# A change to a kernel

A Trainium2 kernel in Tile. Each change is traced through the code before it is run; then its result is given, and at the end why.

## The inputs

From the reference program:

~~~python
D_MODEL = 2048
BATCH = 1
SEQ = 256
DEPTH = 1
DEC_BATCH = 8
DEC_SEQ = 4
PAST_LEN = 2048
PAGE_SIZE = 128
N_META = 16
D_FF = 256 * ((8 * D_MODEL // 3 + 255) // 256)
W_POOL = D_MODEL // 2
W_SSM = D_MODEL // 2
POOL_WINDOWS = (2, 4, 8, 16)
N_POOL_GROUPS = len(POOL_WINDOWS)
POOL_GW = W_POOL // N_POOL_GROUPS
POOL_HIST = max(POOL_WINDOWS) - 1
SSM_GS = 16
N_SSM_GROUPS = W_SSM // SSM_GS
SSM_STATE = 64
W_IN = W_POOL + W_SSM + 2 * D_MODEL
RMS_EPS = 1e-6
kernel_name = "gated_pool_s5_macaron_decoder_step"
~~~

The reference program's inputs, by name, type and shape:

~~~text
x_prompt: float32 [1, 256, 2048]
x_sample: float32 [8, 4, 2048]
state_pool: float32 [1, 8, 15, 1024]
state_ssm_re: float32 [1, 8, 64, 64]
state_ssm_im: float32 [1, 8, 64, 64]
meta_tokens: float32 [16, 2048]
norm_ffn1: float32 [1, 2048]
ffn1_w_gate: float32 [1, 2048, 5632]
ffn1_w_up: float32 [1, 2048, 5632]
ffn1_w_down: float32 [1, 5632, 2048]
norm_mix: float32 [1, 2048]
w_in: float32 [1, 2048, 6144]
b_gate: float32 [1, 4096]
pool_w: float32 [1, 4, 256, 256]
pool_scale: float32 [1, 1024]
ssm_lambda_re: float32 [1, 64, 64]
ssm_lambda_im: float32 [1, 64, 64]
ssm_log_dt: float32 [1, 64]
ssm_b_re: float32 [1, 64, 64, 16]
ssm_b_im: float32 [1, 64, 64, 16]
ssm_c_re: float32 [1, 64, 16, 64]
ssm_c_im: float32 [1, 64, 16, 64]
ssm_d: float32 [1, 1024]
glu_w: float32 [1, 1024, 1024]
glu_b: float32 [1, 1024]
w_branch_a: float32 [1, 1024, 2048]
w_branch_b: float32 [1, 1024, 2048]
w_out: float32 [1, 2048, 2048]
norm_ffn2: float32 [1, 2048]
ffn2_w_gate: float32 [1, 2048, 5632]
ffn2_w_up: float32 [1, 2048, 5632]
ffn2_w_down: float32 [1, 5632, 2048]
final_norm: float32 [2048]
~~~

## The kernel

This version passes the check below. Parts that the changes do not touch are left out, as marked.

~~~python
import math
from contextlib import ExitStack
import concourse.bass as bass
import concourse.tile as tile
from concourse import mybir
from concourse.masks import make_identity
from concourse._compat import with_exitstack
F32 = mybir.dt.float32
F32R = mybir.dt.float32r
I32 = mybir.dt.int32
AF = mybir.ActivationFunctionType
ALU = mybir.AluOpType
PSUM = bass.MemoryType.PSUM
DRAM = bass.MemoryType.DRAM
P = 128
D = 2048
KD = D // P
DFF = 5632
NF = DFF // P
NMETA = 16
NPR = 256
NB = 8
NS = 4
NT = NMETA + NPR + NB * NS
NL = NT - NMETA
S0 = NMETA + NPR
EPS = 1e-6
FC = 4
KC = 4
AHEAD = 2
RAW = 4
SETRATE = 1.0
MIXRATE = 2.2
WP = 1024
KW = WP // P
HIST = 15
WINDOWS = (2, 4, 8, 16)
NJ = 32
JB = 2
NA = S0 // 16
NTV = 16 + NA
PAUSE = 2
BUFS = 6
KUFS = 6
MAGIC = 12582912.0
RSQRT_BITS = 1597463007.0 - 2147483648.0
TOK = [(0, 128), (128, 128), (256, 48)]
VROWS = {"norm_ffn1": (0, 16), "norm_mix": (16, 16), "norm_ffn2": (32, 16), "final_norm": (48, 16),
         "b_gate": (64, 32), "pool_scale": (96, 8), "ssm_d": (104, 8), "glu_b": (112, 8)}
def host_consts():
    import numpy as np
# ... lines 52 to 61 left out
    for b in range(NB):
        s[b, S0 + b * NS] = s[NB + b, S0 + b * NS] = 1.0
    return {"consts": c, "starts": s}
class Ctx:
    pass
def nm(g, s):
    g.uid += 1
    return f"{s}_{g.uid}"
def weight_order():
    def cols(name, c0, kd):
        return [(name, k0, KC, c0) for k0 in range(0, kd, KC)]
    def ffn_order(i):
        out = []
        down = lambda c: [(f"ffn{i}_w_down", c * FC, FC, q * 256) for q in range(8)]
        for p in range(NF // 2):
            out += cols(f"ffn{i}_w_gate", p * 256, KD) + cols(f"ffn{i}_w_up", p * 256, KD)
            if p >= 3 and p % 2 == 1:
                out += down((p - 3) // 2)
        return out + down(NF // FC - 1)
    out = ffn_order(1)
    for p in range(KW // 2):
        out += cols("w_in", WP + p * 256, KD)
    for p in range(KW // 2):
        out += cols("w_in", p * 256, KD)
    out += [("pool_w", 0, 4, 0), ("pool_w", 4, 4, 0)]
    for p in range(KD // 2):
        out += cols("w_in", 2 * WP + p * 256, KD) + cols("w_branch_a", p * 256, KW)
    for p in range(KD // 2):
        out += cols("w_in", 2 * WP + D + p * 256, KD)
    for p in range(KW // 2):
        out += cols("glu_w", p * 256, KW)
    for p in range(KD // 2):
        out += cols("w_branch_b", p * 256, KW)
    for p in range(KD // 2):
        out += cols("w_out", p * 256, KD)
    return out + ffn_order(2)
class Weights:
    def __init__(self, g, pool):
        self.g, self.pool = g, pool
        self.order = weight_order()
        self.raw, self.parts = {}, {}
        self.loaded = self.cut = self.used = 0
    def load(self):
        if self.loaded >= len(self.order):
            return
        g, i = self.g, self.loaded
        name, k0, kk, c0 = self.order[i]
        if name == "pool_w":
            src = g.I[name][0].rearrange("g (k p) c -> p (g k) c", p=P)[:, k0:k0 + kk]
        else:
            src = g.I[name][0][k0 * P:(k0 + kk) * P, c0:c0 + 256].rearrange("(k p) c -> p k c", p=P)
        self.raw[i] = self.pool.tile([P, KC, 256], F32, tag="raw", name=nm(g, "raw"), bufs=RAW)
        g.nc.sync.dma_start(self.raw[i], src)
        self.loaded += 1
    def split(self):
        if self.cut >= len(self.order):
            return
        g, nc, i = self.g, self.g.nc, self.cut
        raw = self.raw.pop(i)
        hi = self.pool.tile([P, KC, 256], F32R, tag="whi", name=nm(g, "whi"), bufs=AHEAD + 1)
        nc.scalar.copy(hi, raw)
        lo = self.pool.tile([P, KC, 256], F32R, tag="wlo", name=nm(g, "wlo"), bufs=AHEAD + 1)
        nc.vector.tensor_tensor(lo, raw, hi.bitcast(F32), ALU.subtract)
        self.parts[i] = hi, lo
        self.cut += 1
    def take(self, *key):
        i = self.used
        assert self.order[i] == key, (self.order[i], key)
        while self.cut < min(i + 1 + AHEAD, len(self.order)):
            if self.loaded <= self.cut:
                self.load()
            self.split()
        while self.loaded < min(self.cut + RAW, len(self.order)):
            self.load()
        self.used += 1
        return self.parts.pop(i)
def setup(ctx, tc, I):
    g = Ctx()
    nc = tc.nc
    g.tc, g.nc, g.I = tc, nc, I
    g.uid = 0
    g.side, g.rate, g.owed, g.post, g.paused = None, 0, 0.0, [], False
    g.dram = ctx.enter_context(tc.tile_pool(name="dram", bufs=1, space=DRAM))
    g.const = ctx.enter_context(tc.tile_pool(name="const", bufs=1))
    g.w = Weights(g, ctx.enter_context(tc.tile_pool(name="wpool", bufs=2)))
    g.act = ctx.enter_context(tc.tile_pool(name="act", bufs=1))
    g.parts = {"X": (g.act, 2 * KD)}
    g.psum = ctx.enter_context(tc.tile_pool(name="psum", bufs=5, space=PSUM))
    g.psaux = ctx.enter_context(tc.tile_pool(name="psaux", bufs=3, space=PSUM))
    g.ident = g.const.tile([P, P], F32, name="ident")
    make_identity(nc, g.ident)
    g.ones = g.const.tile([P, P], F32, name="ones")
    nc.vector.memset(g.ones, 1.0)
    g.vec = g.const.tile([P, 120], F32, name="vec")
    g.hc = g.const.tile([P, NT + NTV + 2], F32, name="hc")
    g.isc = g.dram.tile([32, JB, NT], F32R, name="isc")
    return g
def load_vectors(g, pool):
    nc, I = g.nc, g.I
    vr = pool.tile([P, P], F32, name="vr")
    for name, (r0, n) in VROWS.items():
        src = I[name] if name == "final_norm" else I[name][0]
        nc.scalar.dma_start(vr[r0:r0 + n], src.rearrange("(k p) -> k p", p=P))
    ps = bank(g, "vt", aux=True)
    nc.tensor.transpose(ps[:, :120], vr[:120], g.ident[:120, :120])
    nc.vector.tensor_copy(g.vec, ps[:, :120])
    nc.gpsimd.dma_start(g.hc, I["consts"])
def vcol(g, name, i):
    c = VROWS[name][0] + i
    return g.vec[:, c:c + 1]
def step(g):
    post, g.post = g.post, []
    for f in post:
        f()
    g.owed += g.rate
    while g.owed >= 1.0:
        g.owed -= 1.0
        got = next(g.side, None) if g.side is not None else None
        if got is None:
            g.side = None
        if got == PAUSE:
            g.rate, g.owed, g.paused = 0, 0.0, True
def flush(g):
    post, g.post = g.post, []
    for f in post:
        f()
def drain(g):
    while g.side is not None:
        if next(g.side, None) is None:
            g.side = None
def mm3(g, ps, wh, wl, x, start, stop):
    mm = g.nc.tensor.matmul
    mm(ps, wh, x[0], start=start, stop=False)
    mm(ps, wh, x[1], start=False, stop=False)
    mm(ps, wl, x[0], start=False, stop=stop)
def bank(g, name, aux=False):
    return (g.psaux if aux else g.psum).tile([P, 512], F32, tag="ps", name=nm(g, name))
def part(g, which, n):
    pool, bufs = g.parts[which]
    return pool.tile([P, NT], F32R, tag=which, name=nm(g, which), bufs=bufs)[:, :n]
def split(g, src, n, which, scale=None):
    nc = g.nc
    hi, lo = part(g, which, n), part(g, which, n)
    if scale is None:
        nc.scalar.copy(hi, src)
        nc.vector.tensor_tensor(lo, src, hi.bitcast(F32), ALU.subtract)
    else:
        nc.scalar.activation(hi, src, AF.Copy, scale=scale)
        nc.vector.scalar_tensor_tensor(lo, src, scale, hi.bitcast(F32), ALU.mult, ALU.subtract)
    return hi, lo
class Norm:
    def __init__(self, g, gain, n, which):
        self.g, self.gain, self.n, self.which = g, gain, n, which
        self.x = []
        self.acc = None
        self.r = None
    def add(self, m, xt, add=None):
        self.x.append(split(self.g, xt, self.n, self.which, vcol(self.g, self.gain, m)))
        self.square(m, xt, add)
    def square(self, m, xt, add=None):
        g, n, nc = self.g, self.n, self.g.nc
        if m == 0:
            self.acc = g.act.tile([P, NT], F32, tag="acc", name=nm(g, "acc"))[:, :n]
            nc.scalar.activation(self.acc, xt, AF.Square)
        else:
            sq = g.act.tile([P, NT], F32, tag="sq", name=nm(g, "sq"), bufs=2)[:, :n]
            nc.scalar.activation(sq, xt, AF.Square)
            (add or nc.vector.tensor_tensor)(self.acc, self.acc, sq, ALU.add)
    def toks(self):
        return [(0, P), (P, P), (self.n - P, P)]
    def inverse(self):
        g, nc = self.g, self.g.nc
        ps = bank(g, "ss", aux=True)
        for i, (t0, tn) in enumerate(self.toks()):
            nc.tensor.matmul(ps[:, 2 * i:2 * i + 2], self.acc[:, t0:t0 + tn], g.ones[:, :2], start=True, stop=True)
        y = g.act.tile([P, 3], F32, tag="rt", name=nm(g, "rt"))
        rsqrt(g, y, ps[:, 0:6:2], [P, 3])
        dg = g.act.tile([P, 3, P], F32, tag="dg", name=nm(g, "dg"))
        nc.vector.tensor_tensor(dg, g.ident.unsqueeze(1).to_broadcast([P, 3, P]),
                                y.unsqueeze(2).to_broadcast([P, 3, P]), ALU.mult)
        pr = bank(g, "rb", aux=True)
        for i, (t0, tn) in enumerate(self.toks()):
            nc.tensor.matmul(pr[:, t0:t0 + tn], g.ones, dg[:, i], start=True, stop=True)
        return pr[:, :self.n]
    def finish(self):
        self.r = self.g.act.tile([P, NT], F32, tag="rs_y", name=nm(self.g, "rs_y"), bufs=1)[:, :self.n]
        self.g.nc.vector.tensor_copy(self.r, self.inverse())
    def scaled(self, xts, pool):
        g, n, nc = self.g, self.n, self.g.nc
        pr = self.inverse()
        for m, xt in enumerate(xts):
            xn = pool.tile([P, NT], F32, tag="gs", name=nm(g, "xn"), bufs=2)[:, :n]
            nc.vector.scalar_tensor_tensor(xn, xt, vcol(g, self.gain, m), pr, ALU.mult, ALU.mult)
            self.x.append(split(g, xn, n, self.which))
def rsqrt(g, y, src, shape):
    V = g.nc.vector
    v, t = (g.act.tile(shape, F32, tag=f"rv{i}", name=nm(g, "rv")) for i in range(2))
    q = g.act.tile(shape, I32, tag="rq", name=nm(g, "rq"))
    V.tensor_scalar(v, src, 1.0 / D, EPS, ALU.mult, ALU.add)
    V.tensor_scalar(q, v.bitcast(I32), -0.5, RSQRT_BITS, ALU.mult, ALU.add)
    V.tensor_scalar(v, v, 0.5, None, ALU.mult)
    cur = q.bitcast(F32)
    for _ in range(3):
        V.tensor_tensor(t, cur, cur, ALU.mult)
        V.tensor_tensor(t, t, v, ALU.mult)
        V.scalar_tensor_tensor(y, t, 1.5, cur, ALU.subtract, ALU.mult)
        cur = y
def load_x(g, tp, norm):
    nc, I = g.nc, g.I
    xp = I["x_prompt"][0]
    xs = I["x_sample"].rearrange("b s d -> (b s) d")
    Q = KC * P
    tks = []
    def fetch(c):
        cs = slice(c * Q, (c + 1) * Q)
        tk = [tp.tile([P, Q], F32, tag=f"tok{i}", name=nm(g, "tok"), bufs=2) for i in range(3)]
        nc.sync.dma_start(tk[0][0:NMETA], I["meta_tokens"][:, cs])
        nc.sync.dma_start(tk[0][NMETA:P], xp[0:P - NMETA, cs])
        nc.sync.dma_start(tk[1], xp[P - NMETA:2 * P - NMETA, cs])
        nc.sync.dma_start(tk[2][0:NMETA], xp[2 * P - NMETA:NPR, cs])
        nc.sync.dma_start(tk[2][NMETA:48], xs[:, cs])
        tks.append(tk)
    def turn(c):
        for f in range(KC):
            m = c * KC + f
            ps = bank(g, "tx", aux=True)
            for i, (t0, tn) in enumerate(TOK):
                nc.tensor.transpose(ps[:, t0:t0 + tn], tks[c][i][:tn, f * P:(f + 1) * P], g.ident[:tn, :tn])
            norm.add(m, ps[:, :NT], nc.gpsimd.tensor_tensor)
            nc.vector.tensor_copy(g.x[m], ps[:, :NT])
    return fetch, turn
def proj(g, name, c0, xs, n, kd, before=None):
    ps = [bank(g, "pj")[:, :n] for _ in range(2)]
    for k0 in range(0, kd, KC):
        if before is not None:
            before(k0 // KC)
        wh, wl = g.w.take(name, k0, KC, c0)
        for kk in range(KC):
            k = k0 + kk
            for f in range(2):
                fs = slice(f * P, (f + 1) * P)
                mm3(g, ps[f], wh[:, kk, fs], wl[:, kk, fs], xs[k], k == 0, k == kd - 1)
        step(g)
    return ps
def ffn(g, pool, norm, i, hpart, done, before=None):
    nc, n = g.nc, norm.n
    h = []
    nchunk = NF // FC
    def gate_up(p):
        gs = []
        pg = proj(g, f"ffn{i}_w_gate", p * 256, norm.x, n, KD, before if p == 0 else None)
        def gated():
            if norm.r is None:
                norm.finish()
            for ps in pg:
                t = pool.tile([P, NT], F32, tag="gs", name=nm(g, "gs"), bufs=2)[:, :n]
                nc.vector.tensor_tensor(t, ps, norm.r, ALU.mult)
                nc.scalar.activation(t, t, AF.Silu)
                gs.append(t)
        g.post.append(gated)
        pu = proj(g, f"ffn{i}_w_up", p * 256, norm.x, n, KD)
        def upped():
            for f, ps in enumerate(pu):
                us = pool.tile([P, NT], F32, tag="us", name=nm(g, "us"), bufs=2)[:, :n]
                nc.vector.tensor_tensor(us, ps, norm.r, ALU.mult)
                nc.vector.tensor_tensor(us, us, gs[f], ALU.mult)
                h.append(split(g, us, n, hpart))
        g.post.append(upped)
    def added(m, ps):
        xm = g.x[m][:, NT - n:]
        nc.vector.scalar_tensor_tensor(xm, ps, 0.5, xm, ALU.mult, ALU.add)
    def down(c):
        for q in range(8):
            wh, wl = g.w.take(f"ffn{i}_w_down", c * FC, FC, q * 256)
            for dd in range(2):
                ds_ = slice(dd * P, (dd + 1) * P)
# ... lines 338 to 340 left out
                def out(m=q * 2 + dd, ps=ps):
                    added(m, ps)
                    if c == nchunk - 1:
                        done(m)
                if dd == 0:
                    first = out
            step(g)
            g.post += [first, out]
    for p in range(NF // 2):
        gate_up(p)
        if p >= 3 and p % 2 == 1:
            down((p - 3) // 2)
    down(nchunk - 1)
def dexp(g, pool, dst, src):
    nc = g.nc
    shape = [P, NJ]
    a, n, q, rd = (pool.tile(shape, F32, tag=f"ex{i}", name=nm(g, "ex")) for i in range(4))
    ni = pool.tile(shape, I32, tag="exi", name=nm(g, "exi"))
    nc.vector.tensor_scalar(a, src, -100.0, 89.0, ALU.max, ALU.min)
    nc.vector.tensor_scalar(n, a, 1.4426950408889634, MAGIC, ALU.mult, ALU.add)
    nc.vector.tensor_scalar(n, n, MAGIC, -127.0, ALU.subtract, ALU.max)
    nc.vector.scalar_tensor_tensor(rd, n, -0.693359375, a, ALU.mult, ALU.add)
    nc.vector.scalar_tensor_tensor(rd, n, 2.12194440e-4, rd, ALU.mult, ALU.add)
# ... lines 364 to 370 left out
def ssm_setup(g):
    nc, I, tc = g.nc, g.I, g.tc
    V = nc.vector
    tt, ts_, stt = V.tensor_tensor, V.tensor_scalar, V.scalar_tensor_tensor
    C = g.const
    g.rdec = C.tile([P, NJ], F32, name="rdec")
    g.clhs = [C.tile([P, NJ, 32], F32, name=f"clhs{i}") for i in range(3)]
    g.esc = [g.dram.tile([P, 3, JB, NT], F32, name=f"esc{b}") for b in range(NJ // JB)]
    g.bsc = [g.dram.tile([P, 3 * JB, P], F32R, name=f"bsc{b}") for b in range(NJ // JB)]
    tv = g.hc[:, NT:NT + NTV]
    with ExitStack() as cs_:
        sp = cs_.enter_context(tc.tile_pool(name="ssmset", bufs=1))
        T = lambda name, shape, **k: sp.tile(shape, F32, name=nm(g, name), tag=name, **k)
# ... lines 384 to 390 left out
        ps = bank(g, "pt", aux=True)
# ... lines 392 to 400 left out
        ts_(f, th, 1.0 / (2 * math.pi), MAGIC, ALU.mult, ALU.add)
        ts_(f, f, MAGIC, None, ALU.subtract)
        for c in (-6.28125, -1.934051513671875e-3, -1.2556659146019e-06):
            stt(th, f, c, th, ALU.mult, ALU.add)
        ts_(f, th, 1.0 / (2 * math.pi), None, ALU.mult)
        ts_(fh, f, 1.5 * 2.0 ** 11, 1.5 * 2.0 ** 11, ALU.add, ALU.subtract)
        tt(f, f, fh, ALU.subtract)
        lbr, lbi, cr, ci, dn, t0 = (T(f"l{i}", [P, NJ]) for i in range(6))
        nr = T("nr", [P, NJ])
        yield 1
        c1 = ExitStack()
        sp = c1.enter_context(tc.tile_pool(name="ssmtab", bufs=1))
        T = lambda name, shape, **k: sp.tile(shape, F32, name=nm(g, name), tag=name, **k)
        Tr, Ti = T("Tr", [P, NJ, NTV]), T("Ti", [P, NJ, NTV])
        HJ = NJ // 2
        for hf in range(2):
# ... lines 417 to 420 left out
            tt(u, fh[:, js].unsqueeze(2).to_broadcast(sh), tvb, ALU.mult)
            ts_(v, u, MAGIC, MAGIC, ALU.add, ALU.subtract)
            tt(u, u, v, ALU.subtract)
            tt(v, f[:, js].unsqueeze(2).to_broadcast(sh), tvb, ALU.mult)
            tt(u, u, v, ALU.add)
            yield 1
            ts_(n4, u, 4.0, MAGIC, ALU.mult, ALU.add)
            ts_(n4, n4, MAGIC, None, ALU.subtract)
            stt(u, n4, -0.25, u, ALU.mult, ALU.add)
            ts_(u, u, 2 * math.pi, None, ALU.mult)
# ... lines 431 to 442 left out
            a_, b_ = y2, v
            stt(b_, n4, -1.0, n4, ALU.mult, ALU.min)
            ts_(a_, b_, 1.0, None, ALU.add)
            stt(b_, b_, 2.0, n4, ALU.add, ALU.mult)
            tr, ti = Tr[:, js], Ti[:, js]
            tt(tr, c_, a_, ALU.mult)
            tt(n4, u, b_, ALU.mult)
            tt(tr, tr, n4, ALU.subtract)
            yield 1
            tt(ti, u, a_, ALU.mult)
# ... lines 453 to 456 left out
        for b in range(NJ // JB):
# ... lines 458 to 460 left out
            er, es, ed = ee[:, 0], ee[:, 1], ee[:, 2]
            for e, x0, y0, x1, y1, op in ((er, Tr, Tr, Ti, Ti, ALU.subtract), (e0, Tr, Ti, Ti, Tr, ALU.add)):
                for jj in range(JB):
                    j = b * JB + jj
                    lo3 = lambda t: t[:, j, 0:16].unsqueeze(1).to_broadcast(s3)
                    hi3 = lambda t: t[:, j, 16:NTV].unsqueeze(2).to_broadcast(s3)
                    f3 = lambda t: t[:, jj, :S0].rearrange("p (a b) -> p a b", b=16)
                    tt(f3(e), hi3(x0), lo3(y0), ALU.mult)
                    tt(f3(t2), hi3(x1), lo3(y1), ALU.mult)
                    yield 1
                tt(e[:, :, :S0], e[:, :, :S0], t2[:, :, :S0], op)
                yield 1
            tt(es[:, :, :S0], er[:, :, :S0], e0[:, :, :S0], ALU.add)
            yield 1
            tt(ed[:, :, :S0], er[:, :, :S0], e0[:, :, :S0], ALU.subtract)
            for k in range(3):
                for jj in range(JB):
                    nc.scalar.copy(ee[:, k, jj, S0:].rearrange("p (b s) -> p b s", s=NS),
                                   ee[:, k, jj, 0:NS].unsqueeze(1).to_broadcast([P, NB, NS]))
            nc.gpsimd.dma_start(g.esc[b], ee)
            yield 1
        tt(lbr, g.rdec, Tr[:, :, 1], ALU.mult)
        tt(lbi, g.rdec, Ti[:, :, 1], ALU.mult)
        tt(dn, lr, lr, ALU.mult)
        tt(t0, li, li, ALU.mult)
        tt(dn, dn, t0, ALU.add)
        V.reciprocal(dn, dn)
        ts_(nr, lbr, 1.0, None, ALU.subtract)
        tt(cr, nr, lr, ALU.mult)
        tt(t0, lbi, li, ALU.mult)
# ... lines 491 to 493 left out
        tt(t0, nr, li, ALU.mult)
        tt(ci, ci, t0, ALU.subtract)
        tt(ci, ci, dn, ALU.mult)
        c1.close()
        sp = cs_.enter_context(tc.tile_pool(name="ssmmat", bufs=1))
        T = lambda name, shape, **k: sp.tile(shape, F32, name=nm(g, name), tag=name, **k)
        h0 = [T(f"h0{i}", [P, NB, NJ]) for i in range(2)]
        for i, name in enumerate(("state_ssm_re", "state_ssm_im")):
            src = I[name][0].rearrange("b (j a) p -> (b j) (a p)", a=2)
            hrs = []
            for q in range(2):
                hr = T("hr", [P, P], bufs=4)
                nc.gpsimd.dma_start(hr, src[q * P:(q + 1) * P])
                hrs.append(hr)
            yield 1
            yield 1
            ps = bank(g, "h0", aux=True)
            for q, hr in enumerate(hrs):
                nc.tensor.transpose(ps[:, q * P:(q + 1) * P], hr, g.ident)
            V.tensor_copy(h0[i].rearrange("p b j -> p (b j)"), ps[:, :256])
# ... lines 514 to 517 left out
        tt(t8, h0[1], bc(lbi), ALU.mult)
        tt(ah[0], ah[0], t8, ALU.subtract)
        yield 1
        tt(ah[1], h0[1], bc(lbr), ALU.mult)
# ... lines 522 to 525 left out
        SB = [P, NJ, 16]
        bb = [T(f"bb{i}", SB) for i in range(2)]
        for i, name in enumerate(("ssm_b_re", "ssm_b_im")):
            nc.gpsimd.dma_start(bb[i], I[name][0].rearrange("(j a) p c -> (a p) j c", a=2))
        bc = lambda t: t.unsqueeze(2).to_broadcast(SB)
# ... lines 531 to 533 left out
        tt(m2, bb[1], bc(ci), ALU.mult)
        tt(bx[0], m1, m2, ALU.subtract)
        yield 1
        tt(m1, bb[0], bc(ci), ALU.mult)
# ... lines 538 to 542 left out
        cs = [T(f"cs{i}", [P, 8, 64]) for i in range(3)]
        for i, name in enumerate(("ssm_c_im", "ssm_c_re")):
            nc.gpsimd.dma_start(cs[2 - i], I[name][0].rearrange("(i g) c p -> (g c) i p", i=8))
        tt(cs[0], cs[1], cs[2], ALU.subtract)
        yield 1
        cx = [T(f"cx{i}", [P, 8, 2, 64]) for i in range(3)]
# ... lines 549 to 552 left out
        G = 4
        bds = {}
        def spread(h, i):
            if i == 0:
                bds[h] = T("bd", [P, G, 3, P], bufs=2)
                nc.gpsimd.memset(bds[h], 0.0)
            hj = slice(h * G, (h + 1) * G)
            bv = bds[h][:, :, i, :96].rearrange("p j (r a c) -> p j r a c", r=3, a=2)
            for a in range(2):
                for r in range(3):
                    nc.scalar.copy(bv[a * 64:(a + 1) * 64, :, r, a], bx[i][a * 64:(a + 1) * 64, hj])
            for r in range(2):
                nc.scalar.copy(bds[h][:, :, i, 96 + r * NB:96 + (r + 1) * NB], ah[i][:, :, hj].rearrange("p b j -> p j b"))
        def turned(h, q, jj, bl):
            ps = bank(g, "bt", aux=True)
            for i in range(3):
                nc.tensor.transpose(ps[:, i * P:(i + 1) * P], bds[h][:, q * JB + jj, i], g.ident)
            b3 = bl[:, jj * 3:jj * 3 + 3].rearrange("p i s -> p (i s)")
            nc.scalar.copy(b3, ps[:, :3 * P])
            tt(b3[64:96 + NB], ps[64:96 + NB, :3 * P], b3[64:96 + NB].bitcast(F32), ALU.subtract)
        for h in range(NJ // G + 1):
            if h < NJ // G:
# ... lines 575 to 577 left out
            if h >= 1:
                for q in range(G // JB):
                    bl = sp.tile([P, 3 * JB, P], F32R, name=nm(g, "bl"), tag="bl", bufs=2)
# ... lines 581 to 586 left out
        indr = sp.tile([32, JB, NT], F32R, name="indr")
# ... lines 588 to 599 left out
class Scan:
    def __init__(self, g, sp, usc, stk):
        self.g, self.sp, self.usc, self.up = g, sp, usc, stk
        self.st = g.mix.tile([P, 2, NB + 1, NJ], F32, name="states")
        self.stk = [sp.tile([P, JB, NT], F32R, name=f"stk{i}") for i in range(2)]
        for t in self.stk:
            g.nc.gpsimd.dma_start(t[96:], g.isc)
        self.sparts = []
        self.yps = {}
    def tile(self, name, bufs):
        return self.sp.tile([P, JB, NT], F32, tag=name, name=nm(self.g, name), bufs=bufs)
    def load(self, sb):
        g, sp, nc = self.g, self.sp, self.g.nc
        i, half = divmod(sb, 4 // JB)
        ee = sp.tile([P, 3, JB, NT], F32, tag="ee", name=nm(g, "ee"), bufs=2)
        bl = sp.tile([P, 3 * JB, P], F32R, tag="bl", name=nm(g, "bl"), bufs=1)
        nc.gpsimd.dma_start(self.stk[sb % 2][:96], self.up[i][half * JB:(half + 1) * JB].rearrange("j r t -> r j t"))
        nc.gpsimd.dma_start(bl, g.bsc[sb])
        nc.gpsimd.dma_start(ee, g.esc[sb])
        if half == 0:
            self.u = sp.tile([P, NL], F32, tag="u", name=nm(g, "u"), bufs=2)
            nc.gpsimd.dma_start(self.u, self.usc[i])
        return dict(ee=ee, bl=bl, bu={}, u=self.u)
    def into(self, sb, s, k):
        ri, jj = ((2, 0), (2, 1), (1, 0), (1, 1), (0, 0), (0, 1))[k]
        if jj == 0:
            s["bu"][ri] = self.tile("bu", BUFS)
        ps = bank(self.g, "bu", aux=True)[:, :NT]
        self.g.nc.tensor.matmul(ps, s["bl"][:, jj * 3 + ri], self.stk[sb % 2][:, jj], start=True, stop=True)
        self.g.nc.scalar.copy(s["bu"][ri][:, jj], ps)
    def outof(self, sb, s):
        g = self.g
        i, half = divmod(sb, 4 // JB)
        if half == 0:
            self.yps[i] = bank(g, "yps", aux=True)[:, :NL]
        for jj in range(JB):
            o = (half * JB + jj) * 32
            for k, h in enumerate((2, 1, 0)):
                g.nc.tensor.matmul(self.yps[i][o:o + 32], g.clhs[h][:, sb * JB + jj], s["k"][h][:, jj, NMETA:],
                                   start=k == 0, stop=k == 2)
    def act(self, i, u):
        g, nc = self.g, self.g.nc
        y = g.act.tile([P, NT], F32, tag="acc", name=nm(g, "gy"))[:, :NL]
        w = g.act.tile([P, NT], F32, tag="rs_y", name=nm(g, "gw"))[:, :NL]
# ... lines 644 to 647 left out
        nc.scalar.activation(w, w, AF.Sigmoid, scale=2.0 * 0.044715 * math.sqrt(2.0 / math.pi))
# ... lines 649 to 652 left out
    def rows(self, sb, s):
        g, nc = self.g, self.g.nc
        tt = nc.vector.tensor_tensor
        scan = lambda o, f, x: nc.vector.tensor_tensor_scan(fl(o), fl(f), fl(x), 0.0, ALU.mult, ALU.add)
        fl = lambda x: x.rearrange("p j t -> p (j t)")
        L = lambda x: x[:, :, NMETA:]
# ... lines 659 to 661 left out
        d0 = self.tile("d0", 1)
# ... lines 663 to 665 left out
        k1, k3, k2 = (self.tile("kk", KUFS) for _ in range(3))
# ... lines 667 to 669 left out
        def states():
            for ri, h in enumerate((k2, k3)):
                tt(self.st[:, ri, :, js].rearrange("p k j -> p j k"), k1[:, :, S0 - 1::NS], h[:, :, S0 - 1::NS],
                   ALU.subtract)
# ... lines 674 to 713 left out
    def store(self, O, sp):
        g, nc = self.g, self.g.nc
        for ri in range(2):
            src = self.st[:, ri].rearrange("p k j -> p (k j)")
            sm = O[6 + ri][0].rearrange("b (j a) p -> (b j) (a p)", a=2)
            pm = O[4 + ri][0, 0].rearrange("(j a) p -> j (a p)", a=2)
            for c0, cn, dst in ((0, NJ, pm), (NJ, P, sm[0:P]), (NJ + P, P, sm[P:2 * P])):
                ps = bank(g, "so", aux=True)
                nc.tensor.transpose(ps[:cn, :P], src[:, c0:c0 + cn], g.ident)
                so = sp.tile([P, P], F32, tag="so", name=nm(g, "so"), bufs=2)
                nc.scalar.copy(so[:cn], ps[:cn, :P])
                nc.gpsimd.dma_start(dst, so[:cn])
                yield 1
class Pool:
    def __init__(self, g, O):
        self.g, self.O = g, O
        pool, bufs = g.parts["Y"]
        T = lambda: pool.tile([P, NT], F32, tag="Y", name=nm(g, "pt"), bufs=bufs)
        self.u, self.d = T(), T()
        self.s = [T(), T()]
        LE = HIST + NS
        cut = lambda t, k: t[:, k * NB * LE:(k + 1) * NB * LE].rearrange("p (b t) -> p b t", t=LE)
        t1, t2 = T(), T()
        self.e, self.f = cut(t1, 0), [cut(t1, 1), cut(t2, 0)]
        self.LE = LE
        self.hist = {}
    def fetch(self, i):
        g = self.g
        h = g.mix.tile([NB * HIST, P], F32, tag="hist", name=nm(g, "hist"), bufs=2)
        g.nc.gpsimd.dma_start(h, g.I["state_pool"][0].rearrange("b t w -> (b t) w")[:, i * P:(i + 1) * P])
        self.hist[i] = h
    def tile(self, i, ps):
        g, nc, O = self.g, self.g.nc, self.O
        tt, stt = nc.vector.tensor_tensor, nc.vector.scalar_tensor_tensor
        w = WINDOWS[i // 2]
        u, d, LE = self.u, self.d[:, :NL], self.LE
        th = bank(g, "ph", aux=True)
        nc.tensor.transpose(th[:, :NB * HIST], self.hist.pop(i), g.ident[:NB * HIST, :NB * HIST])
        nc.scalar.copy(u, ps)
        e = self.e
        nc.scalar.copy(e[:, :, :HIST], th[:, :NB * HIST].rearrange("p (b t) -> p b t", t=HIST))
        nc.scalar.copy(e[:, :, HIST:], ps[:, S0:].rearrange("p (b s) -> p b s", s=NS))
        s, es, k, a = u, e, 1, 0
        while k < w:
            s2, e2 = self.s[a], self.f[a]
            tt(s2[:, 2 * k - 1:S0], s[:, 2 * k - 1:S0], s[:, k - 1:S0 - k], ALU.add)
            tt(e2[:, :, 2 * k - 1:], es[:, :, 2 * k - 1:], es[:, :, k - 1:LE - k], ALU.add)
            s, es, k, a = s2, e2, 2 * k, a ^ 1
        stt(d[:, :NPR], s[:, NMETA:S0], 1.0 / w, u[:, NMETA:S0], ALU.mult, ALU.subtract)
        stt(d[:, NPR:].rearrange("p (b s) -> p b s", s=NS), es[:, :, HIST:], 1.0 / w, e[:, :, HIST:],
            ALU.mult, ALU.subtract)
        tp = bank(g, "po", aux=True)
        nt = NT - (S0 - HIST)
        nc.tensor.transpose(tp[:nt, :P], u[:, S0 - HIST:], g.ident)
        up = g.mix.tile([nt, P], F32, tag="up", name=nm(g, "up"), bufs=2)
        nc.scalar.copy(up, tp[:nt, :P])
        cs = slice(i * P, (i + 1) * P)
        nc.gpsimd.dma_start(O[2][0, 0, :, cs], up[:HIST])
        nc.gpsimd.dma_start(O[3][0, :, HIST - NS:, cs], up[HIST:])
        return split(g, d, NL, "Y")
def mixer(g, norm, O):
    nc = g.nc
    live = [(a[:, NMETA:], b[:, NMETA:]) for a, b in norm.x]
    msc = [g.dram.tile([P, NL], F32, name=f"msc{m}") for m in range(KD)]
    gsc = [g.dram.tile([P, NL], F32, name=f"gsc{m}") for m in range(KD)]
    usc, stks, merged = [], [], []
    Z = lambda: g.act.tile([P, NT], F32, tag="sq", name=nm(g, "z"), bufs=2)[:, :NL]
    def u_in(i, ps):
        u = Z_(i)
        nc.scalar.copy(u, ps[:, NMETA:])
        hi = g.act.tile([P, NT], F32R, tag="acc", name=nm(g, "uh"))
        lo = g.act.tile([P, NT], F32R, tag="rs_y", name=nm(g, "ul"))
        nc.scalar.copy(hi, ps)
        nc.vector.tensor_tensor(lo, ps, hi.bitcast(F32), ALU.subtract)
        uk = g.dram.tile([P, NL], F32, name=nm(g, "usc"))
        nc.sync.dma_start(uk, u)
        stk = g.dram.tile([4, 96, NT], F32R, name=nm(g, "stk"))
        for k, x in enumerate((hi, lo, hi)):
            nc.gpsimd.dma_start(stk[:, k * 32:(k + 1) * 32], x)
        usc.append(uk)
        stks.append(stk)
    Z_ = lambda i: Z()
    def gate(ps, c):
        z = Z()
        nc.scalar.activation(z, ps, AF.Sigmoid, bias=vcol(g, "b_gate", c))
        return z
    with ExitStack() as cm:
        g.mix = cm.enter_context(g.tc.tile_pool(name="mix", bufs=1))
        with ExitStack() as cs:
            sp = cs.enter_context(g.tc.tile_pool(name="scan", bufs=1))
            scan = Scan(g, sp, usc, stks)
            pool = Pool(g, O)
            for p in range(KW // 2):
                ps = proj(g, "w_in", WP + p * 256, norm.x, NT, KD)
                g.post += [lambda i=2 * p + f, q=ps[f]: u_in(i, q) for f in range(2)]
                if p == 0:
                    g.side, g.rate = scan.run(), MIXRATE
                    g.owed = -2 * MIXRATE
            dparts, aparts = [], []
            for p in range(KW // 2):
                for f in range(2):
                    pool.fetch(2 * p + f)
                ps = proj(g, "w_in", p * 256, norm.x, NT, KD)
                g.post += [lambda i=2 * p + f, q=ps[f]: dparts.append(pool.tile(i, q)) for f in range(2)]
            flush(g)
            nc.gpsimd.dma_start(O[3][0, :, :HIST - NS], g.I["state_pool"][0, :, NS:])
            for q in range(4):
                if q % 2 == 0:
                    wh, wl = g.w.take("pool_w", 2 * q, 4, 0)
                for f in range(2):
                    ps = bank(g, "pw")[:, :NL]
                    for k in range(2):
                        fs = slice(f * P, (f + 1) * P)
                        kk = 2 * (q % 2) + k
                        mm3(g, ps, wh[:, kk, fs], wl[:, kk, fs], dparts[2 * q + k], k == 0, k == 1)
                    g.post.append(lambda i=2 * q + f, ps=ps: aparts.append(
                        split(g, ps, NL, "Y", vcol(g, "pool_scale", i))))
                    if f == 1:
                        step(g)
            for p in range(KD // 2):
                pg = proj(g, "w_in", 2 * WP + p * 256, live, NL, KD)
                z = []
                g.post.append(lambda: z.extend(gate(pg[f], 2 * p + f) for f in range(2)))
                pa = proj(g, "w_branch_a", p * 256, aparts, NL, KW)
                def gated(p=p, z=z, pa=pa):
                    for f in range(2):
                        nc.vector.tensor_tensor(z[f], pa[f], z[f], ALU.mult)
                        nc.sync.dma_start(msc[2 * p + f], z[f])
                g.post.append(gated)
            for p in range(KD // 2):
                pg = proj(g, "w_in", 2 * WP + D + p * 256, live, NL, KD)
                def gated(p=p, pg=pg):
                    for f in range(2):
                        nc.sync.dma_start(gsc[2 * p + f], gate(pg[f], KD + 2 * p + f))
                g.post.append(gated)
            flush(g)
            drain(g)
        g.side, g.rate = scan.store(O, g.mix), 0.5
        s2 = []
        for p in range(KW // 2):
            ps = proj(g, "glu_w", p * 256, scan.sparts, NL, KW)
            def glu(p=p, ps=ps):
                for f in range(2):
                    m = 2 * p + f
                    z, y = Z(), g.mix.tile([P, NL], F32, tag="ma", name=nm(g, "y"), bufs=3)
                    hi, lo = scan.sparts[m]
                    nc.scalar.activation(z, ps[f], AF.Sigmoid, bias=vcol(g, "glu_b", m))
                    nc.vector.tensor_tensor(y, hi.bitcast(F32), lo.bitcast(F32), ALU.add)
                    nc.vector.tensor_tensor(y, y, z, ALU.mult)
                    s2.append(split(g, y, NL, "Y"))
            g.post.append(glu)
        for p in range(KD // 2):
            T = lambda name: g.mix.tile([P, NL], F32, tag=name, name=nm(g, name), bufs=3)
            zm = []
            for f in range(2):
                z, ma = T("zb"), T("ma")
                nc.gpsimd.dma_start(z, gsc[2 * p + f])
                nc.gpsimd.dma_start(ma, msc[2 * p + f])
                zm.append((z, ma))
            ps = proj(g, "w_branch_b", p * 256, s2, NL, KW)
            def merge(ps=ps, zm=zm):
                for f, (z, ma) in enumerate(zm):
                    nc.vector.tensor_tensor(z, ps[f], z, ALU.mult)
                    nc.vector.tensor_tensor(z, z, ma, ALU.add)
                    merged.append(split(g, z, NL, "X"))
            g.post.append(merge)
        return merged, cm.pop_all()
def final(g, ctx, O):
    nc = g.nc
    yp = ctx.enter_context(g.tc.tile_pool(name="yout", bufs=1))
    toks = ((0, P), (P, P), (2 * P, NB * NS))
    ys = [yp.tile([tn, D], F32, name=f"y{i}") for i, (t0, tn) in enumerate(toks)]
    norm = Norm(g, "final_norm", NL, "Y")
    held = []
    def done(m):
        xm = g.x[m][:, NMETA:]
        norm.square(m, xm)
        xg = yp.tile([P, NL], F32, tag="xg", name=nm(g, "xg"), bufs=4)
        nc.scalar.activation(xg, xm, AF.Copy, scale=vcol(g, "final_norm", m))
        held.append(xg)
        if m % 4 == 3:
            four = list(held)
            held.clear()
            def turn():
                for i, (t0, tn) in enumerate(toks):
                    ps = bank(g, "ty", aux=True)
                    for q in range(4):
                        nc.tensor.transpose(ps[:tn, q * P:(q + 1) * P], four[q][:, t0:t0 + tn], g.ident)
                    eng = nc.scalar.copy if i == 0 else nc.vector.tensor_copy
                    eng(ys[i][:, (m - 3) * P:(m + 1) * P], ps[:tn])
            g.post.append(turn)
    def close():
        ss = yp.tile([P, 3], F32, name="ssq")
        nc.vector.memset(ss, 1.0)
        ps = bank(g, "ssq", aux=True)
        for i, (t0, tn) in enumerate(toks):
            nc.tensor.matmul(ps[:tn, 2 * i:2 * i + 2], norm.acc[:, t0:t0 + tn], g.ones[:, :2], start=True, stop=True)
            nc.vector.tensor_copy(ss[:tn, i:i + 1], ps[:tn, 2 * i:2 * i + 1])
        r = yp.tile([P, 3], F32, name="fr")
        rsqrt(g, r, ss, [P, 3])
        dst = (O[0][0, 0:P], O[0][0, P:2 * P], O[1].rearrange("b s d -> (b s) d"))
        for i, (t0, tn) in enumerate(toks):
            for q in range(2):
                y = ys[i][:, q * 1024:(q + 1) * 1024]
                if q == 0:
                    nc.vector.tensor_scalar(y, y, r[:tn, i:i + 1], None, ALU.mult)
                else:
                    nc.scalar.activation(y, y, AF.Copy, scale=r[:tn, i:i + 1])
                nc.sync.dma_start(dst[i][:, q * 1024:(q + 1) * 1024], y)
    return done, close
def body(ctx, tc, I, O):
    ctx.enter_context(tc.manual_schedule())
    g = setup(ctx, tc, I)
    nc = g.nc
    n1 = Norm(g, "norm_ffn1", NT, "X")
    n2 = Norm(g, "norm_mix", NT, "X")
    xsc = [g.dram.tile([P, NL], F32, name=f"xsc{m}") for m in range(KD)]
    with ExitStack() as c1:
        xpool = c1.enter_context(tc.tile_pool(name="xp1", bufs=1))
        fpool = c1.enter_context(tc.tile_pool(name="ffn1", bufs=1))
        g.parts["H"] = (fpool, 4 * FC)
        g.x = [xpool.tile([P, NT], F32, tag="x", name=f"x{m}", bufs=KD) for m in range(KD)]
        ct = ExitStack()
        tp = ct.enter_context(tc.tile_pool(name="tok", bufs=1))
        load_vectors(g, tp)
        fetch, turn = load_x(g, tp, n1)
        fetch(0)
        g.w.load()
        fetch(1)
        turn(0)
        g.w.load()
        def before(c):
            if c == 0:
                g.w.split()
            if c + 2 < 4:
                fetch(c + 2)
            if c + 1 < 4:
                turn(c + 1)
            if c == 3:
                ct.close()
                g.side, g.rate = ssm_setup(g), SETRATE
        def done(m):
            n2.square(m, g.x[m])
            nc.gpsimd.dma_start(xsc[m], g.x[m][:, NMETA:])
        ffn(g, fpool, n1, 1, "H", done, before)
        flush(g)
        g.rate = 0
        while not g.paused and next(g.side) != PAUSE:
            pass
        n2.scaled(g.x, fpool)
        drain(g)
    ypool = ctx.enter_context(tc.tile_pool(name="acty", bufs=1))
    g.parts["Y"] = (ypool, 2 * KD)
    merged, cm = mixer(g, n2, O)
    with ExitStack() as c2:
        c2.enter_context(cm)
        xpool = c2.enter_context(tc.tile_pool(name="xp2", bufs=1))
        fpool = c2.enter_context(tc.tile_pool(name="ffn2", bufs=1))
        n3 = Norm(g, "norm_ffn2", NL, "Y")
        g.x = [xpool.tile([P, NT], F32, tag="x", name=f"xx{m}", bufs=KD) for m in range(KD)]
        for m in range(KD):
            nc.gpsimd.dma_start(g.x[m][:, NMETA:], xsc[m])
        for p in range(KD // 2):
            ps = proj(g, "w_out", p * 256, merged, NL, KD)
            def out(p=p, ps=ps):
                for f in range(2):
                    xm = g.x[2 * p + f][:, NMETA:]
                    nc.vector.tensor_tensor(xm, ps[f], xm, ALU.add)
                    n3.add(2 * p + f, xm)
            g.post.append(out)
        done, close = final(g, c2, O)
        ffn(g, fpool, n3, 2, "X", done)
        flush(g)
        flush(g)
        close()
INS = ["x_prompt", "x_sample", "state_pool", "state_ssm_re", "state_ssm_im", "meta_tokens",
       "norm_ffn1", "ffn1_w_gate", "ffn1_w_up", "ffn1_w_down", "norm_mix", "w_in", "b_gate", "pool_w",
       "pool_scale", "ssm_lambda_re", "ssm_lambda_im", "ssm_log_dt", "ssm_b_re", "ssm_b_im", "ssm_c_re",
       "ssm_c_im", "ssm_d", "glu_w", "glu_b", "w_branch_a", "w_branch_b", "w_out", "norm_ffn2",
       "ffn2_w_gate", "ffn2_w_up", "ffn2_w_down", "final_norm"]
OUTS = [(1, NPR, D), (NB, NS, D), (1, 1, HIST, WP), (1, NB, HIST, WP),
        (1, 1, 64, 64), (1, 1, 64, 64), (1, NB, 64, 64), (1, NB, 64, 64)]
def kernel(**inputs):
# ... lines 997 to 1002 left out
    I = {n: nc.dram_tensor(f"in_{n}", a.shape, mybir.dt.from_np(a.dtype), kind="ExternalInput").ap()
         for n, a in arrays.items()}
    O = [nc.dram_tensor(f"out_{i}", s, F32, kind="ExternalOutput").ap() for i, s in enumerate(OUTS)]
    with tile.TileContext(nc) as tc, ExitStack() as ctx:
        body(ctx, tc, I, O)
    r = run_bass_kernel_spmd(nc, [{f"in_{n}": a for n, a in arrays.items()}], core_ids=[0])
    return tuple(r.results[0][f"out_{i}"] for i in range(len(OUTS)))
~~~

## The check

Each version is built for the chip and then run in the instruction-level simulator with its race detector on. The run must end, and the outputs must be finite and agree with the reference within bounds. A version can fail by a data race, a semaphore race, a deadlock, NaN or inf, wrong values, a read of memory that it has not written, or a refusal by the build. The simulator fills memory that was never written with NaN and refuses most reads of bytes that still belong to an earlier tile. Tile gives a tile its slot at its first write; tiles of one tag take their slots in the order in which the code first writes them, while other ready work may be reordered; a deadlock over slots is found when the kernel is built.

## Change 1, to the kernel above

~~~diff
--- before.py
+++ after.py
@@ -27,7 +27,7 @@
 EPS = 1e-6
 FC = 4
 KC = 4
-AHEAD = 2
+AHEAD = 1
 RAW = 4
 SETRATE = 1.0
 MIXRATE = 2.2
@@ -100,7 +100,7 @@
         self.g, self.pool = g, pool
         self.order = weight_order()
         self.raw, self.parts = {}, {}
-        self.loaded = self.cut = self.used = 0
+        self.loaded = self.nhi = self.nlo = self.used = 0
     def load(self):
         if self.loaded >= len(self.order):
             return
@@ -113,26 +113,24 @@
         self.raw[i] = self.pool.tile([P, KC, 256], F32, tag="raw", name=nm(g, "raw"), bufs=RAW)
         g.nc.sync.dma_start(self.raw[i], src)
         self.loaded += 1
-    def split(self):
-        if self.cut >= len(self.order):
-            return
-        g, nc, i = self.g, self.g.nc, self.cut
-        raw = self.raw.pop(i)
-        hi = self.pool.tile([P, KC, 256], F32R, tag="whi", name=nm(g, "whi"), bufs=AHEAD + 1)
-        nc.scalar.copy(hi, raw)
-        lo = self.pool.tile([P, KC, 256], F32R, tag="wlo", name=nm(g, "wlo"), bufs=AHEAD + 1)
-        nc.vector.tensor_tensor(lo, raw, hi.bitcast(F32), ALU.subtract)
-        self.parts[i] = hi, lo
-        self.cut += 1
+    def high(self):
+        i = self.nhi
+        if i < len(self.order):
+            hi = self.pool.tile([P, KC, 256], F32R, tag="whi", name=nm(self.g, "whi"), bufs=AHEAD + 2)
+            self.g.nc.scalar.copy(hi, self.raw[i])
+            self.parts[i] = hi
+            self.nhi += 1
+    def low(self):
+        i = self.nlo
+        if i < len(self.order):
+            raw, hi = self.raw.pop(i), self.parts[i]
+            lo = self.pool.tile([P, KC, 256], F32R, tag="wlo", name=nm(self.g, "wlo"), bufs=AHEAD + 2)
+            self.g.nc.vector.tensor_tensor(lo, raw, hi.bitcast(F32), ALU.subtract)
+            self.parts[i] = hi, lo
+            self.nlo += 1
     def take(self, *key):
         i = self.used
-        assert self.order[i] == key, (self.order[i], key)
-        while self.cut < min(i + 1 + AHEAD, len(self.order)):
-            if self.loaded <= self.cut:
-                self.load()
-            self.split()
-        while self.loaded < min(self.cut + RAW, len(self.order)):
-            self.load()
+        assert self.order[i] == key and self.nlo > i, (self.order[i], key)
         self.used += 1
         return self.parts.pop(i)
 def setup(ctx, tc, I):
@@ -170,9 +168,10 @@
     c = VROWS[name][0] + i
     return g.vec[:, c:c + 1]
 def step(g):
-    post, g.post = g.post, []
-    for f in post:
-        f()
+    g.w.high()
+    flush(g)
+    g.w.low()
+    g.w.load()
     g.owed += g.rate
     while g.owed >= 1.0:
         g.owed -= 1.0
@@ -209,6 +208,14 @@
         nc.scalar.activation(hi, src, AF.Copy, scale=scale)
         nc.vector.scalar_tensor_tensor(lo, src, scale, hi.bitcast(F32), ALU.mult, ALU.subtract)
     return hi, lo
+def splits(g, srcs, n, which):
+    nc = g.nc
+    out = [(part(g, which, n), part(g, which, n)) for _ in srcs]
+    for (hi, lo), src in zip(out, srcs):
+        nc.scalar.copy(hi, src)
+    for (hi, lo), src in zip(out, srcs):
+        nc.vector.tensor_tensor(lo, src, hi.bitcast(F32), ALU.subtract)
+    return out
 class Norm:
     def __init__(self, g, gain, n, which):
         self.g, self.gain, self.n, self.which = g, gain, n, which
@@ -321,11 +328,12 @@
         g.post.append(gated)
         pu = proj(g, f"ffn{i}_w_up", p * 256, norm.x, n, KD)
         def upped():
-            for f, ps in enumerate(pu):
-                us = pool.tile([P, NT], F32, tag="us", name=nm(g, "us"), bufs=2)[:, :n]
-                nc.vector.tensor_tensor(us, ps, norm.r, ALU.mult)
-                nc.vector.tensor_tensor(us, us, gs[f], ALU.mult)
-                h.append(split(g, us, n, hpart))
+            us = [pool.tile([P, NT], F32, tag="us", name=nm(g, "us"), bufs=2)[:, :n] for _ in range(2)]
+            for f in range(2):
+                nc.vector.tensor_tensor(us[f], pu[f], norm.r, ALU.mult)
+            for f in range(2):
+                nc.vector.tensor_tensor(us[f], us[f], gs[f], ALU.mult)
+            h.extend(splits(g, us, n, hpart))
         g.post.append(upped)
     def added(m, ps):
         xm = g.x[m][:, NT - n:]
@@ -473,12 +481,12 @@
             tt(es[:, :, :S0], er[:, :, :S0], e0[:, :, :S0], ALU.add)
             yield 1
             tt(ed[:, :, :S0], er[:, :, :S0], e0[:, :, :S0], ALU.subtract)
+            yield 1
             for k in range(3):
                 for jj in range(JB):
                     nc.scalar.copy(ee[:, k, jj, S0:].rearrange("p (b s) -> p b s", s=NS),
                                    ee[:, k, jj, 0:NS].unsqueeze(1).to_broadcast([P, NB, NS]))
             nc.gpsimd.dma_start(g.esc[b], ee)
-            yield 1
         tt(lbr, g.rdec, Tr[:, :, 1], ALU.mult)
         tt(lbi, g.rdec, Ti[:, :, 1], ALU.mult)
         tt(dn, lr, lr, ALU.mult)
@@ -853,14 +861,15 @@
         for p in range(KW // 2):
             ps = proj(g, "glu_w", p * 256, scan.sparts, NL, KW)
             def glu(p=p, ps=ps):
+                z, y = [Z() for _ in range(2)], [g.mix.tile([P, NL], F32, tag="ma", name=nm(g, "y"), bufs=3) for _ in range(2)]
                 for f in range(2):
                     m = 2 * p + f
-                    z, y = Z(), g.mix.tile([P, NL], F32, tag="ma", name=nm(g, "y"), bufs=3)
                     hi, lo = scan.sparts[m]
-                    nc.scalar.activation(z, ps[f], AF.Sigmoid, bias=vcol(g, "glu_b", m))
-                    nc.vector.tensor_tensor(y, hi.bitcast(F32), lo.bitcast(F32), ALU.add)
-                    nc.vector.tensor_tensor(y, y, z, ALU.mult)
-                    s2.append(split(g, y, NL, "Y"))
+                    nc.scalar.activation(z[f], ps[f], AF.Sigmoid, bias=vcol(g, "glu_b", m))
+                    nc.vector.tensor_tensor(y[f], hi.bitcast(F32), lo.bitcast(F32), ALU.add)
+                for f in range(2):
+                    nc.vector.tensor_tensor(y[f], y[f], z[f], ALU.mult)
+                s2.extend(splits(g, y, NL, "Y"))
             g.post.append(glu)
         for p in range(KD // 2):
             T = lambda name: g.mix.tile([P, NL], F32, tag=name, name=nm(g, name), bufs=3)
@@ -875,7 +884,7 @@
                 for f, (z, ma) in enumerate(zm):
                     nc.vector.tensor_tensor(z, ps[f], z, ALU.mult)
                     nc.vector.tensor_tensor(z, z, ma, ALU.add)
-                    merged.append(split(g, z, NL, "X"))
+                merged.extend(splits(g, [z for z, _ in zm], NL, "X"))
             g.post.append(merge)
         return merged, cm.pop_all()
 def final(g, ctx, O):
@@ -941,12 +950,17 @@
         g.w.load()
         fetch(1)
         turn(0)
+        g.w.high()
+        g.w.low()
         g.w.load()
         def before(c):
             if c == 0:
-                g.w.split()
-            if c + 2 < 4:
-                fetch(c + 2)
+                fetch(2)
+                g.w.load()
+                fetch(3)
+                g.w.load()
+                g.w.high()
+                g.w.low()
             if c + 1 < 4:
                 turn(c + 1)
             if c == 3:
~~~

### Trace

1. The diff, hunk by hunk.
- `AHEAD` goes from 2 to 1. The counter `cut` becomes `nhi` and `nlo`.
- `split` becomes `high` (ACT copy, tag `whi`) and `low` (DVE subtract, tag `wlo`), with `bufs=AHEAD + 2`. `take` no longer loads or splits.
- `step` now issues `high`, the posted work, `low`, `load`, then the side generator.
- `splits` is new: all `hi` copies, then all `lo` subtracts.
- `upped`, `glu` and `merge` use it. Tags touched include `us`, `H`, `sq`, `ma`, `zb`, `Y`, `X`.
- In `ssm_setup` one `yield 1` moves ahead of the copies and the DMA.
- In `body`, fragment 0 is prepared early. `before(0)` now fetches token chunks 2 and 3, loads twice and prepares fragment 1.

2. Space: `whi` and `wlo` had 2+1 = 3 slots and have 1+2 = 3 now. Each tile is still 4 KiB per partition. Nothing grows.

3. Start-up counts. The loads are 0, 1 and then 2, with `high`/`low` of fragment 0 between. `before(0)` loads 3 and 4. Fragment 4 takes the `raw` slot of fragment 0, whose last reader `low(0)` is already issued. Then `high(1)` and `low(1)` run, so `nhi = nlo = 2` and `loaded = 5`. `take(0)` finds `nlo > 0`, and its assert holds.

4. Is `fetch(3)` a trap? Tags `tok0..2` have `bufs=2`. Chunk 3 needs the slots of chunk 1, which `turn(1)` reads, and `turn(1)` is written after `fetch(3)`. The SP queue therefore holds at chunk 3. `turn(1)` itself needs chunk 1 (already issued), aux banks and ACT/DVE work. `high(1)` before it needs only `raw[1]`, loaded earlier. No arc leads from `turn(1)` back to the stalled SP DMAs, so at queue level this resolves. Whether the builder under `manual_schedule` accepts such a forward slot wait is not settled by printed lines.

5. Steady state with one take per step. Before `take(i)`, `nhi = i+2`. The matmuls of i are issued, then `step` issues `high(i+2)`. For i=0 this is fragment 2 in the third slot. For i=1, `high(3)` takes the slot of fragment 0, whose matmuls are already issued. At most i, i+1 and i+2 are live in three slots. `raw` likewise gains one and loses one each step, with three waiting. This holds for `proj`, and for `down` as far as its printed `take` and `step` go (its matmul lines are left out).

6. Does every `step` have a take? The pool section does not:
`if q % 2 == 0: wh, wl = g.w.take("pool_w", 2 * q, 4, 0)` gives takes at q = 0 and 2, while `if f == 1: step(g)` gives steps at q = 0, 1, 2, 3. That is two takes and four steps. The former `take` bounded `cut` by `i + 1 + AHEAD`, so extra steps did nothing to weights. The new `high` is bounded only by `i < len(self.order)`.

7. By hand, with i the first `pool_w` fragment and `nhi = i+2`:
- q=0: take i, step, `high(i+2)`. Live: i, i+1, i+2.
- q=1: step, `high(i+3)` takes the slot of i, whose q=1 matmuls are issued. No stall.
- q=2: take i+1, step, `high(i+4)` needs the slot of i+1, still to be read by the q=3 matmuls.
- q=3: step, `high(i+5)` needs the slot of i+2, not yet taken by anything.

Afterwards `nhi = i+6` with `used = i+2`: four unconsumed fragments against three slots. The surplus persists: the step after `take(k)` issues `high(k+4)`, which needs the slot of fragment k+1, whose matmuls come in the next group.

8. Is such a forward wait harmless, as in step 4? At q=2, ACT holds at `high(i+4)` until the q=3 matmuls. Those need `dparts[6]` and `dparts[7]`, flushed before the loop, the already prepared `wh`/`wl`, and banks. Eight `pw` banks over five slots: the last two reuse those of q=0 f=1 and q=1 f=0, whose evacuations precede `high(i+4)`. Main PE work passes. Side work in that step could close a cycle through aux banks, since `into` is drained by ACT copies queued behind `high`. `run` is left out, so that stays a possibility only.

9. Does a later group depend on ACT work queued behind its own `high`? At the junction of `glu_w` and `w_branch_b`, `glu` for p=3 is appended after its `proj` returns. It is run by the first `step` inside `proj(g, "w_branch_b", 0, s2, NL, KW)`. With k the first `w_branch_b` fragment:
- PE: matmuls of k on `s2[0..3]`.
- `step`: ACT gets `high(k+4)`, whose `whi` slot is that of k+1. Then `flush` gives ACT the two Sigmoids and the `hi` copies of `s2[6]` and `s2[7]`.
- PE: the group of k+1, k0 = 4, reads `xs[4..7]`, so it includes `s2[6]` and `s2[7]`.

The Trainium skill's PSUM page calls the ScalarE queue strict FIFO. So `high(k+4)` waits for the release of fragment k+1, after its last matmul. That matmul waits for `s2[7]`, and `s2[7]` waits behind `high(k+4)` on ACT. The cycle closes with no help from omitted lines. Reordering would not save it if written engine order holds, which is what `manual_schedule` suggests. If slots are assigned in written order, the failure comes still sooner, at `high(i+4)` or even `fetch(3)`, with the same kind of result.

10. Could the surplus have vanished before then? Every `proj` between pairs one take with one step, and `load` issues one fragment per step, so `raw[nhi]` always exists. `flush` and `drain` call no `high`. The surplus of two is intact at k.

11. The remaining places. `upped`: two `us` tiles for two slots, with `H` first writes in order hi, hi, lo, lo and the same 16 slots. `glu`: two `Z` tiles for two slots and two `ma` for three, each written before it is read. `merge`: both `zb` tiles are complete before `splits`. The operands are SBUF tiles with the dtypes of the old `split`, on ACT and DVE as before. The moved `yield 1` leaves the copies ahead of the `esc` DMA in code order, and Tile orders them. These close.

12. Weighing: the cycle of step 9 is met on every in-order schedule. Slot stalls at steps 4 and 7 can only bring a deadlock forward. No wrong value or race was found, since Tile makes the writer wait rather than overwrite. The forecast is a deadlock over the `whi` slots, most likely reported by the build.

Verdict before the run: it deadlocks (chance of passing: 4 in 100).

### Result

The version deadlocked.

~~~text
DeadlockException: Deadlock detected!
Tile bl_1924_12290 (needed by I-12292, InstDMACopy from kernel.py::625) is waiting for a slot of tag 'bl' of pool 'scan' (bufs=1); all of that tag's slots are held by bl_1851_12003.
Tile whi_1894_12176 (needed by I-12177, InstTensorCopy from kernel.py::120) is waiting for a slot of tag 'whi' of pool 'wpool' (bufs=3); all of that tag's slots are held by whi_1864_12073, whi_1873_12103, whi_1882_12139.
Tile bu_1909_12212 (needed by I-12213, InstMatmult from kernel.py::636) is waiting for a slot of tag 'ps' of pool 'psaux' (bufs=3); all of that tag's slots are held by bu_1904_12196, bu_1905_12202, yps_1810_11787.
Tile raw_1918_12281 (needed by I-12282, InstDMACopy from kernel.py::114) is waiting for a slot of tag 'raw' of pool 'wpool' (bufs=4); all of that tag's slots are held by raw_1879_12115, raw_1888_12151, raw_1900_12188, raw_1914_12245.
If the tiles on a line above must be live at the same time, raise bufs= for their tag or give some of them another tag.
  line 1020, in kernel: with tile.TileContext(nc) as tc, ExitStack() as ctx:
~~~

## Trying a fix

Steps 6 to 8 found it: `pool_w` has two takes for four steps, so `whi_1894` finds all three slots held; the other lines are stalled behind it. Gate `step` on `used`. `glu` also overfills `ma`: two prefetched tiles plus two `y` for three slots; one `y` moves to `zb`.

~~~diff
--- before.py
+++ after.py
@@ -169,8 +169,11 @@
     return g.vec[:, c:c + 1]
 def step(g):
-    g.w.high()
+    due = g.w.nhi < g.w.used + AHEAD + 1
+    if due:
+        g.w.high()
     flush(g)
-    g.w.low()
-    g.w.load()
+    if due:
+        g.w.low()
+        g.w.load()
     g.owed += g.rate
     while g.owed >= 1.0:
@@ -862,5 +865,5 @@
             ps = proj(g, "glu_w", p * 256, scan.sparts, NL, KW)
             def glu(p=p, ps=ps):
-                z, y = [Z() for _ in range(2)], [g.mix.tile([P, NL], F32, tag="ma", name=nm(g, "y"), bufs=3) for _ in range(2)]
+                z, y = [Z() for _ in range(2)], [g.mix.tile([P, NL], F32, tag=t, name=nm(g, "y"), bufs=3) for t in ("ma", "zb")]
                 for f in range(2):
                     m = 2 * p + f
~~~

After take i, `used` is i+1 and `nhi` is i+2, so one advance is due; a step without a take adds none, and three `whi`, three `wlo` and four `raw` slots suffice. The last `glu` finds one free slot in each of `ma` and `zb` beside the two prefetched pairs. No space is added. The left-out lines of `run` and `rows` remain the risk, since ACT work now precedes the posted work there. Chance of passing: 85 in 100.

The patched version passed the check.

The run confirms that the patched version passes as a whole, though it was not run on a chip. Neither hunk was run alone, so the `glu` hunk is not proven by it. The patch cures the fault for the check: weights advance once per take, and the other three orderings of the change stay. It gives up only the weight work of the two steps without a take. That the `bu` line stands behind `whi_1894` rests partly on the omitted `run`.

## Why change 1 failed

A first write waits for a free slot of its tag, as the message shows, and `manual_schedule` in `body` keeps each engine's instructions in the written order, so what is written behind a stalled `high` on ACT waits too. Before the change, `take` bounded `cut` by `i + 1 + AHEAD`, so extra steps added no weights.

The same slot rule governs `glu`: before the change `y[0]` was finished before the next `y` was written, so one free `ma` slot beside the prefetched pair was enough.

On a chip. The build stops while the instructions are being ordered, so no program exists and nothing reaches a chip.

The trace in hindsight. Steps 6 and 7 decided it, and they hold. Step 8 named the reported path, aux banks drained behind `high`, but left it possible and at q=2; it rested on the omitted `run`. Step 9's later cycle was never reached, and the patched version lacks its surplus.

Step 3: "`loaded = 5`" is false. Two loads, then two in `before(0)`, make 4, and fragment 4 is loaded in the first `step`. Step 5: "three waiting" is two. Step 11: "two `ma` for three" is false as a proof that the place closes. At the junction two prefetched `ma` tiles and two `y` tiles need four slots, and `y[1]` is written before `y[0]` is finished: a second deadlock, which no run showed.

The result settles that the build gets past `fetch(3)` and `high(i+4)`, so the places that the last sentence of step 9 names are wrong. By the tile numbers the stalled copy is `high(i+5)` of q=3, with i+2, i+3 and i+4 in the three slots.

To carry over. When a prefetch bounded by the consumer's index becomes one advance per step, count takes against steps in every loop that calls `step`. Where two tiles of a tag become live together, also count the tiles of that tag that later code has already written ahead.
